# A change to a kernel

A Trainium2 kernel in raw Bass. Each change is traced through the code before it is run; then its result is given, and at the end why.

## The inputs

From the reference program:

~~~python
D_MODEL = 1024
BATCH = 1
SEQ = 512
DEPTH = 2
DEC_BATCH = 8
DEC_SEQ = 8
PAST_LEN = 2048
PAGE_SIZE = 128
D_MIX = D_MODEL
RET_HEADS = 4
RET_DK = D_MIX // 2 // RET_HEADS
RET_DV = RET_DK
RET_WIDTH = RET_HEADS * RET_DV
RET_CHUNK = 128
MLA_HEADS = 4
MLA_NOPE = 128
MLA_ROPE = 64
MLA_DV = (D_MIX - RET_WIDTH) // MLA_HEADS
MLA_WIDTH = MLA_HEADS * MLA_DV
Q_RANK = 384
KV_RANK = 256
MLA_SCALE = (MLA_NOPE + MLA_ROPE) ** -0.5
ATTN_BLOCK = 128
ROPE_BASE = 10000.0
EPS = 1e-6
GN_EPS = 1e-5
NEG_INF = -1e30
IN_COLS = 2 * RET_HEADS * RET_DK + 2 * RET_WIDTH + Q_RANK + KV_RANK + MLA_ROPE + MLA_WIDTH
kernel_name = "hymba_retention_mla_decode_step"
_drawn_inputs = setup_inputs
def setup_inputs(seed: int = 0) -> dict:
    key = jax.random.key(seed)
    ks = jax.random.split(key, 24)
    f32 = jnp.float32
    n_pages = PAST_LEN // PAGE_SIZE
    n_used = DEC_BATCH * n_pages
    n_pool = n_used + n_used // 4
    def nrm(k, shape, scale):
        return jax.random.normal(k, shape, f32) * scale
    def gain(k, n):
        return 1.0 + 0.02 * jax.random.normal(k, (DEPTH, n), f32)
    page_table = jax.random.permutation(ks[0], n_pool)[:n_used].reshape(DEC_BATCH, n_pages).astype(jnp.int32)
    return {
        "x_prompt": nrm(ks[1], (BATCH, SEQ, D_MODEL), 1.0),
        "x_sample": nrm(ks[2], (DEC_BATCH, DEC_SEQ, D_MODEL), 1.0),
        "cache_ckv": nrm(ks[3], (DEPTH, n_pool, PAGE_SIZE, KV_RANK), 1.0),
        "cache_kpe": nrm(ks[4], (DEPTH, n_pool, PAGE_SIZE, MLA_ROPE), 1.0),
        "state_ret": nrm(ks[5], (DEPTH, DEC_BATCH, RET_HEADS, RET_DK, RET_DV), 0.5),
        "page_table": page_table,
        "norm_w": gain(ks[6], D_MODEL),
        "w_in": nrm(ks[7], (DEPTH, D_MODEL, IN_COLS), D_MODEL ** -0.5),
        "q_a_norm_w": gain(ks[8], Q_RANK),
        "w_qb": nrm(ks[9], (DEPTH, Q_RANK, MLA_HEADS * (MLA_NOPE + MLA_ROPE)), Q_RANK ** -0.5),
        "qn_w": gain(ks[10], MLA_NOPE),
        "qp_w": gain(ks[11], MLA_ROPE),
        "kv_a_norm_w": gain(ks[12], KV_RANK),
        "kp_w": gain(ks[13], MLA_ROPE),
        "w_kb": nrm(ks[14], (DEPTH, KV_RANK, MLA_HEADS * MLA_NOPE), KV_RANK ** -0.5),
        "kn_w": gain(ks[15], MLA_NOPE),
        "w_vb": nrm(ks[16], (DEPTH, KV_RANK, MLA_HEADS * MLA_DV), KV_RANK ** -0.5),
        "ret_gn_w": gain(ks[17], RET_WIDTH),
        "w_out": nrm(ks[18], (DEPTH, D_MIX, D_MODEL), D_MIX ** -0.5),
    }
def setup_inputs(seed=0):
    import zlib
    import numpy as np
    out = dict(_drawn_inputs(seed))
    spreads = {}
    factors = {'cache_ckv': 2.788,
     'cache_kpe': 5.388,
     'q_a_norm_w': 8.0,
     'qn_w': 8.0,
     'qp_w': 8.0,
     'kv_a_norm_w': 2.865,
     'kp_w': 2.754,
     'kn_w': 8.0,
     'ret_gn_w': 4.887}
    for name, (base, spread) in spreads.items():
        noise = np.random.default_rng([zlib.crc32(name.encode()), seed]).standard_normal(out[name].shape)
        drawn = base * np.exp(spread * noise) if base else spread * noise
        out[name] = __import__('jax').numpy.asarray(drawn.astype(out[name].dtype))
    for name, factor in factors.items():
        out[name] = (out[name] * factor).astype(out[name].dtype)
    return out
~~~

## The kernel

This version passes the check below. Parts that the changes do not touch are left out, as marked.

~~~python
import numpy as np
import concourse.bass as bass
from concourse import mybir
from concourse.alu_op_type import AluOpType as ALU
FP32 = mybir.dt.float32
FP32R = mybir.dt.float32r
INT32 = mybir.dt.int32
ACT = mybir.ActivationFunctionType
AX = mybir.AxisListType
P = 128
DEPTH, D, SEQ = 2, 1024, 512
NB, NT = 8, 8
PAGE, NPAGE, POOL = 128, 16, 160
H, DK = 4, 128
ROPE, QR, KVR = 64, 384, 256
# ... lines 16 to 20 left out
KC = KVR // P
QC = QR // P
HW = H * DK
# ... lines 24 to 34 left out
PAIRS = NPAGE // 2
HALF = NPAGE // 2
QUARTERS = 4
QPAGES = NPAGE // QUARTERS
KT = NPAGE + 1
HQ = H * NT
# ... lines 41 to 44 left out
def constants():
# ... lines 46 to 72 left out
    parts = [("ident", np.eye(P)), ("neg_half", np.full((P, 1), -0.5)), ("fold", fold), ("pick", pick), ("ones", np.ones((P, P))), ("causal", causal), ("future", future),
# ... lines 74 to 76 left out
    at, place_of, cols = 0, {}, []
# ... lines 78 to 84 left out
def build(nc, x_prompt, x_sample, cache_ckv, cache_kpe, state_ret, page_table, norm_w, w_in, q_a_norm_w,
# ... lines 86 to 100 left out
    ident, ones, neg_half = const_view("ident"), const_view("ones"), const_view("neg_half")
# ... lines 102 to 133 left out
    KP_AT = S0_AT - 4 * NPAGE * ROPE
    HT_AT = END - 2 * 4 * DC * SEQ
    at = [HT_AT]
    hT_lo = place("hT_lo", [P, DC, SEQ], FP32R, at)
    hT_hi = place("hT_hi", [P, DC, SEQ], FP32R, at)
    at = [A0]
# ... lines 140 to 144 left out
    for par in range(2):
        w_hi.append(place(f"w_hi{par}", [P, DC, GW], FP32R, at))
        w_lo.append(place(f"w_lo{par}", [P, DC, GW], FP32R, at))
# ... lines 148 to 151 left out
    at = [NORM_AT]
# ... lines 153 to 159 left out
    at = [A0]
# ... lines 161 to 202 left out
    S = place("S", [P, H, DK], FP32, at)
# ... lines 204 to 221 left out
    at = [QT_AT]
# ... lines 223 to 225 left out
    at = [D0]
    assert NPAGE * KVR <= H * NB * DK
    ckv = [nc.alloc_sbuf_tensor_at("ckv0", [P, NPAGE, KVR], FP32, offset=S0_AT),
           place("ckv1", [P, NPAGE, KVR], FP32, at)]
    kp = [nc.alloc_sbuf_tensor_at("kp0", [P, NPAGE, ROPE], FP32, offset=KP_AT),
# ... lines 231 to 240 left out
    at = [W1_AT]
    cT_hi = place("cT_hi", [P, 2, 2 * KC, P], FP32R, at)
    cT_lo = place("cT_lo", [P, 2, 2 * KC, P], FP32R, at)
    ksq = place("ksq", [P, 2, 2, HQ + HW], FP32, at)
    nope = place("nope", [P, 2, NPAGE, HQ], FP32, at)
    rot = place("rot", [P, 2, NPAGE, HQ], FP32, at)
    kpT = place("kpT", [P, 2, P], FP32, at)
    assert at[0] <= W_END, (at[0], W_END)
    at = [W_END]
# ... lines 250 to 253 left out
    ps = nc.alloc_psum_tensor("ps", [P, 8, 512], FP32)
    layer_sems = []
    def sem(name, per_layer=True):
        s = nc.alloc_semaphore(name)
        if per_layer:
            layer_sems.append(s)
        return s
    NBLK = H * S_TILE
    TURN_AFTER = (-1, 1, 4, 8, 11)
    BANK = (1, 2, 3, 4, 6)
    X_BANKS = (0, 5, 7)
    Y_BANKS = (0, 5)
    OUT_ORDER = [(0, 0), (0, 1), (0, 2), (0, 3), (1, 0), (0, S_TILE), (1, 1), (1, 2), (1, 3), (1, S_TILE)] \
        + [(2, t) for t in range(TILES)]
    NTH = {gt: i + 1 for i, gt in enumerate(OUT_ORDER)}
    N_OUT = len(OUT_ORDER)
    LAST_TILES = (0, 1, 2, S_TILE, 3)
    def nth(g, t, L):
# ... lines 272 to 277 stand in the diff
    N_PAIR = NB * PAIRS
    W_PAR = (None, 1, 0)
    W0_AT_PAIR = (0, 2, 3)
    def mix_tile(k):
        return S_TILE if k == 0 else k - 1
    engines = ("tensor", "scalar", "vector", "gpsimd")
    fresh = sem("layer_counts_cleared", False)
    ident_in, const_in, pages_in = sem("identity_in", False), sem("const_in", False), sem("pages_in", False)
    x_in = [sem(f"x_in{t}", False) for t in range(TILES)]
    norm_in, norm_turned, norm_ok = sem("norm_w_in", False), sem("norm_w_turned", False), sem("norm_w_ready", False)
    wsmall_in, xold_in, s0_in, wout0_in, wout1_in = (sem(n) for n in
        ("wsmall_in", "xold_in", "s0_in", "wout0_in", "wout1_in"))
    raw_in = [sem(f"raw_in{k}") for k in range(4)]
    page_in = [sem(f"page_in{k}") for k in range(2 * QUARTERS)]
    out_done, state_out, x_out = sem("out_done"), sem("state_out"), sem("x_out", False)
    cleared = sem("cleared", False)
# ... lines 294 to 320 left out
    sc_ps, sc_max, p_ok, pT_ps, pT_kept, po_ps, po_ok = (sem(n) for n in
        ("attn_scores_in_psum", "attn_max_ready", "attn_probs_ready", "attn_probs_turned",
         "attn_probs_kept", "attn_out_in_psum", "attn_y_ready"))
    c_turned, c_hi_ok, c_lo_ok, kp_turned, kpT_ok, kk_ps, kk_sq, kk_kept, kk_ss, kk_rs = (sem(n) for n in
        ("page_latents_turned", "page_hi_kept", "page_lo_kept", "page_kpe_turned", "page_kpe_kept",
         "page_keys_in_psum", "page_keys_squared", "page_scores_kept", "page_keys_summed", "page_inv_root"))
    qs_ok, rp_ps, rp_kept, ds_ok, m1_ok, m1_turned, m2_ok, mb_ps, sh_ok, pr_ok = (sem(n) for n in
        ("sequence_queries_beside_w", "rotary_scores_in_psum", "rotary_scores_kept", "half_scores_ready",
         "max_over_tiles", "max_turned", "max_diagonal", "max_spread", "scores_shifted", "probs_ready"))
    den_ok, den_ps, pv_ps, pv_all, on_ok, ot_ps, pv_ok = (sem(n) for n in
        ("denominators_summed", "denominators_turned", "latents_attended_a_quarter", "latents_attended", "latents_divided",
         "attended_turned", "attended_kept"))
    dy_ps = sem("decode_v_in_psum")
    z_s_moved, out_s_moved = sem("z_sample_lo_moved"), sem("out_sample_lo_moved")
    y_ready, y_turned, y_hi, y_lo, out_ps, x_new = (sem(n) for n in
        ("y_ready", "y_turned", "y_hi_kept", "y_lo_kept", "out_in_psum", "x_new_ready"))
    running_sems = [out_done, state_out, wsmall_in, xold_in, wout0_in, wout1_in, w_hi_ok, w_lo_ok,
                    c_turned, c_hi_ok, c_lo_ok, kp_turned, kpT_ok, kk_ps, kk_sq, kk_kept, kk_ss, kk_rs,
                    qs_ok, rp_ps, rp_kept, ds_ok, m1_ok, m1_turned, m2_ok, mb_ps, sh_ok, pr_ok,
                    den_ok, den_ps, pv_ps, pv_all, on_ok, ot_ps, pv_ok, dy_ps,
                    y_ready, y_turned, y_hi, y_lo, out_ps, x_new, out_s_moved] + raw_in + page_in
    OUTS = 8
    X_OUTS = 6
# ... lines 344 to 349 stand in the diff
    def _(sp):
        yp_t = y_prompt[0].rearrange("(t p) d -> p t d", p=P)
        ys_t = y_sample.rearrange("b t d -> (b t) d")
        w_in_t = w_in.rearrange("l (c p) n -> l p c n", p=P)
        w_out_t = w_out.rearrange("l (c p) n -> l p c n", p=P)
        def spread(dst, src, l, n, done):
            row = src[l:l + 1, :] if isinstance(l, int) else src[bass.ds(l, 1), :]
            sp.dma_start(dst, row.to_broadcast((P, n))).then_inc(done, 16)
        def load_w_in(l):
            for k in range(4):
                sp.dma_start(raw[:, k, :, :], w_in_t[l][:, 2 * k:2 * k + 2, 0:GW]).then_inc(raw_in[k], 16)
        def load_small(l):
            spread(gn_b[:, :], ret_gn_w, l, HW, wsmall_in)
            spread(qa_b[:, :], q_a_norm_w, l, QR, wsmall_in)
            spread(kva_b[:, :], kv_a_norm_w, l, KVR, wsmall_in)
            spread(qp_b[:, :], qp_w, l, ROPE, wsmall_in)
# ... lines 366 to 381 left out
        for L in range(DEPTH):
# ... lines 383 to 410 left out
            def load_page(seq, b, n):
                v = sp.value_load(pages[0:1, seq * NPAGE + n:seq * NPAGE + n + 1] if isinstance(seq, int)
                                  else pages[0:1, bass.ds(seq * NPAGE + n, 1)], min_val=0, max_val=POOL - 1)
# ... lines 414 to 416 left out
            def load_seq(seq, b, wait, quarters=range(QUARTERS)):
                for k in quarters:
                    numbers = [load_page(seq, b, k * QPAGES + n) for n in range(QPAGES)]
                    if wait is not None:
                        sp.wait_ge(pv_ps, (wait + L * NB) * QUARTERS + (k + 1))
                    for n, v in enumerate(numbers):
                        sp.dma_start(kp[b][:, k * QPAGES + n, :], kpe_rows[bass.ds(v, 1), :, :]
                                     .rearrange("l p k -> (l p) k")).then_inc(page_in[QUARTERS * b + k], 16)
                        sp.dma_start(ckv[b][:, k * QPAGES + n, :], ckv_rows[bass.ds(v, 1), :, :]
                                     .rearrange("l p k -> (l p) k")).then_inc(page_in[QUARTERS * b + k], 16)
# ... lines 427 to 435 left out
            sp.wait_ge(po_ok, NBLK)
# ... lines 437 to 464 left out
            def store(g):
                cols = slice(OG[g], OG[g + 1])
# ... lines 467 to 487 left out
    def _(pe):
        def product(out, lhs, rhs, first, last):
            (a_hi, a_lo), (b_hi, b_lo) = lhs, rhs
            pe.matmul(out, a_hi, b_hi, start=first, stop=False)
            pe.matmul(out, a_hi, b_lo, start=False, stop=False)
            return pe.matmul(out, a_lo, b_hi, start=False, stop=last)
        def tile_products(out, t, w_h, w_l, chunks=range(DC), w0=None):
            for c in chunks:
# ... lines 496 to 500 left out
                else:
                    rows_t = slice(t * P, (t + 1) * P)
# ... lines 503 to 511 left out
        for L in range(DEPTH):
            def x_turn(t, l=L):
# ... lines 514 to 516 left out
                elif l == 0:
# ... lines 518 to 521 left out
                for half in range(2):
                    u = 2 * t + half
                    if u >= 3:
                        pe.wait_ge(x_lo, u - 2)
                    for c in range(4):
                        m = pe.transpose(ps[:, X_BANKS[u % 3], c * P:c * P + n], zc(t, c0 + (4 * half + c) * P, P),
                                         ident[0:n, 0:n])
# ... lines 529 to 543 left out
            if L == 0:
                x_turn(0)
                pe.wait_ge(norm_in, 16)
                pe.transpose(ps[:, 6, 0:DEPTH * DC], norm8[:, :], ident[0:DEPTH * DC, 0:DEPTH * DC])\
# ... lines 548 to 557 left out
            def latents(t):
# ... lines 559 to 564 left out
                for c in range(KC):
                    pe.transpose(ps[:, 0, c * P:c * P + n], zc(t, C_C + c * P, P), ident[0:n, 0:n])
                pe.transpose(ps[0:ROPE, 0, KC * P:KC * P + n], kpe[0:n, t, :], ident[0:n, 0:n])
                for c in range(QC):
                    m = pe.transpose(ps[:, 1, c * P:c * P + n], zc(t, C_QL + c * P, P), ident[0:n, 0:n])
# ... lines 570 to 581 left out
            def q_project(t):
# ... lines 583 to 587 left out
                for half in range(2):
                    for c in range(QC):
                        cols = slice(half * w, (half + 1) * w)
                        m = product(ps[0:n, half, 0:w], (ql_hi[:, t % 2, c, 0:n], ql_lo(t)[:, c, 0:n]),
# ... lines 592 to 604 left out
            def k_turn(t):
                pe.wait_ge(k_ok, t + 1)
                for h in range(H):
                    m = pe.transpose(ps[:, 2, h * P:(h + 1) * P], kn[:, h, :], ident)
                m.then_inc(k_turned, 1)
            def q_turn(t):
# ... lines 611 to 614 left out
                for h in range(H):
                    m = pe.transpose(ps[:, 5, h * P:h * P + n], qn[0:n, h, :], ident[0:n, 0:n])
                m.then_inc(q_turned, 1)
            def qp_turn(t):
# ... lines 619 to 624 left out
                for h in range(H):
                    m = pe.transpose(ps[0:ROPE, 2, h * P:h * P + n], qp[0:n, 1, h, :], ident[0:n, 0:n])
                m.then_inc(qp_turned, 1)
            def turn_wkb():
                pe.wait_ge(z_kept, (NG - 1) * TILES + S_TILE)
                for h in range(H):
                    for c in range(KC):
                        n = h * KC + c
                        m = pe.transpose(ps[:, 3 + n // 4, (n % 4) * P:(n % 4 + 1) * P],
                                         wkb[:, c, h * DK:(h + 1) * DK], ident)
# ... lines 635 to 655 left out
            def ret_turn(k):
# ... lines 657 to 666 left out
                for j in range(2 * H):
                    m = pe.transpose(ps[:, 6 + j // H, (j % H) * P:(j % H) * P + n], zc(t, j * DK, DK),
                                     ident[0:n, 0:n])
# ... lines 670 to 677 left out
            def step_read():
                pe.wait_ge(s0_in, 16 * H)
                pe.wait_ge(a_ok, 1)
                for half in range(2):
                    for h in range(H):
                        for g in range(GROUPS):
                            m = pe.matmul(ps[g * HQ:(g + 1) * HQ, 6 + half, h * DK:(h + 1) * DK],
                                          qkT[:, h, half * HQ:(half + 1) * HQ], S0[:, h, half * GROUPS + g, :],
                                          start=True, stop=True)
                m.then_inc(qs_ps, 1)
            def step_update(h):
# ... lines 689 to 692 left out
                for half in range(2):
                    toks = slice(half * HQ, (half + 1) * HQ)
                    m = pe.matmul(ps[:, 6 + half, :], z[toks, S_TILE, HW + h * DK:HW + (h + 1) * DK],
                                  vm[toks, :, :].rearrange("p b e -> p (b e)"), start=True, stop=True)
                m.then_inc(up_ps, 1)
            def ret_out(k):
# ... lines 699 to 705 left out
                if k == 0:
                    for half in range(2):
                        pe.matmul(ps[half * HQ:(half + 1) * HQ, 7, :], pick, read[:, half, :], start=True, stop=False)
# ... lines 709 to 720 left out
            def scores(n):
# ... lines 722 to 729 left out
                if n >= 2:
                    pe.wait_ge(po_ok, n - 1)
                keys = (i + 1) * P
                pe.matmul(ps[:, 3 + n % 2, 0:keys], qnT[:, i % 2, h, :], knT[:, h, 0:keys], start=True, stop=False)
                pe.matmul(ps[:, 3 + n % 2, 0:keys], qpT[:, i % 2, h, :], kpeT[:, 0:keys],
                          start=False, stop=True).then_inc(sc_ps, 1)
            def turn_probs(n):
# ... lines 737 to 743 left out
                for j in range(i + 1):
                    m = pe.transpose(ps[:, 5, j * P:(j + 1) * P], pr[:, n % 2, j * P:(j + 1) * P], ident)
# ... lines 746 to 755 left out
            S1 = L * NB
            def first_pages():
                pe.wait_ge(page_in[0], (1 + L * (NB // 2)) * (2 * QPAGES * 16))
                pe.wait_ge(s_ok, S_TILE)
                for j in range(2):
                    for c in range(KC):
                        m = pe.transpose(ps[:, 6, (2 * j + c) * P:(2 * j + c + 1) * P],
                                         ckv[0][:, j, c * P:(c + 1) * P], ident)
                m.then_inc(c_turned, 1)
            def first_rotary_keys():
                pe.wait_ge(r_norm, TILES)
                pe.transpose(ps[:, 7, 0:P], kp[0][:, 0:2, :].rearrange("p n k -> p (n k)"), ident)\
                    .then_inc(kp_turned, 1)
# ... lines 769 to 858 left out
            ret_turn(S_TILE)
            scores(13)
            ret_scores(S_TILE)
            turn_probs(12)
            ret_out(S_TILE)
            turn_probs(13)
            attend(12)
            attend(13)
            scores(14)
            scores(15)
            new_scores()
            turn_probs(14)
            first_pages()
            turn_probs(15)
            first_rotary_keys()
# ... lines 874 to 892 stand in the diff
                    pe.wait_ge(qs_ok, seq + 1)
                pe.wait_ge(c_lo_ok, n + 1)
                for j in tiles:
                    if not (first and q == 0):
                        pe.wait_ge(kk_kept, n * 2 + (j - 1))
                    elif j == 1:
                        pe.wait_ge(po_ok, NBLK)
                    for c in range(KC):
                        a = (cT_hi[:, par, 2 * j + c, :], cT_lo[:, par, 2 * j + c, :])
                        for k, (x, w) in enumerate(((a[0], wq_hi), (a[0], wq_lo), (a[1], wq_hi))):
                            for side in range(2):
                                w0 = b * HQ + side * CUT
                                m = pe.matmul(ps[:, 1 + 2 * j + side, 0:CUT], x, w[:, c, w0:w0 + CUT],
                                              start=c == 0 and k == 0, stop=c == KC - 1 and k == 2)
# ... lines 907 to 916 stand in the diff
            def tail_max_turn(s):
                pe.wait_ge(m1_ok, s + 1)
                pe.transpose(ps[:, 7, O_MT:O_MT + P], m1[:, :], ident).then_inc(m1_turned, 1)
            def tail_max_spread(s):
                pe.wait_ge(m2_ok, s + 1)
                pe.matmul(ps[:, 7, O_MB:O_MB + HQ], ones, mdiag[:, :], start=True, stop=True)\
                    .then_inc(mb_ps, 1)
            def tail_attend(s, b):
                pe.wait_ge(pr_ok, s + 1)
                for n in range(NPAGE):
                    g = n % GROUPS
                    m = pe.matmul(ps[g * HQ:(g + 1) * HQ, 7, O_PV:O_PV + KVR], Pr[:, b, n, :], ckv[b][:, n, :],
                                  start=n < GROUPS, stop=False)
                    if n % QPAGES == QPAGES - 1:
                        m.then_inc(pv_ps, 1)
                w = KVR // GROUPS
                for g in range(GROUPS):
                    cols = slice(g * w, (g + 1) * w)
                    pe.matmul(ps[g * HQ:(g + 1) * HQ, 7, O_PV + g * w:O_PV + (g + 1) * w], Pr[:, b, NPAGE, :],
                              c_new[:, cols], start=False, stop=True)
            def tail_den(s):
                pe.wait_ge(den_ok, s + 1)
                pe.matmul(ps[:, 7, O_DEN:O_DEN + 1], den[:, :, :].rearrange("p g c -> p (g c)"), ones[:, 0:1],
                          start=True, stop=True)\
                    .then_inc(den_ps, 1)
            def tail_turn(s):
                pe.wait_ge(on_ok, s + 1)
                for c in range(KC):
                    o = P + HQ + KVR + 16 + c * HQ
                    m = pe.matmul(ps[:, 7, o:o + HQ], on_s[:, c * P:(c + 1) * P], fold, start=True, stop=True)
                m.then_inc(ot_ps, 1)
# ... lines 948 to 964 stand in the diff
                        if q == 4:
                            tail_attend(seq - 1, 1 - b)
                        if q == 5:
                            tail_den(seq - 1)
                        if q == 6:
                            tail_turn(seq - 1)
            def y_turn(t):
                n = rows(t)
                if t == S_TILE:
                    pe.wait_ge(y_ready, L + 1)
# ... lines 975 to 983 stand in the diff
                    for c in range(4):
                        m = pe.transpose(ps[:, Y_BANKS[half], c * P:c * P + n], zc(t, c0 + c * P, P), ident[0:n, 0:n])
                    m.then_inc(y_turned, 1)
            def out_chunks(g, t, chunks):
                n_cols = OG[g + 1] - OG[g]
                if g == 0:
                    w_h, w_l = w0_hi, w0_lo
                else:
                    w_h, w_l = w_hi[W_PAR[g]], w_lo[W_PAR[g]]
                return tile_products(ps[:, BANK[t], 0:n_cols], t, lambda c: w_h[:, c, 0:n_cols],
                                     lambda c: w_l[:, c, 0:n_cols], chunks)
            def out_begin(g, t):
                if g == 0:
                    if t == 0:
                        pe.wait_ge(w_lo_ok, N_W * L + 4 * (NG + 1))
                    pe.wait_ge(y_lo, N_Y * L + 2 * (t + 1))
# ... lines 1000 to 1008 stand in the diff
                    pe.wait_ge(x_new, N_OUT * L + NTH[g - 1, t])
                out_chunks(g, t, range(DC // 2))
            def out_end(g, t):
                out_chunks(g, t, range(DC // 2, DC)).then_inc(out_ps, 1)
            def out_product(g, t):
                out_begin(g, t)
                out_end(g, t)
            def decoded_values():
                pe.wait_ge(pv_ok, NB * (L + 1))
                pe.wait_ge(wvb_again, 16 * (L + 1))
                for h in range(H):
                    for c in range(KC):
                        m = pe.matmul(ps[0:ST, 7, h * DK:(h + 1) * DK], olat[:, c, h, :],
                                      wvb[:, c, h * DK:(h + 1) * DK], start=c == 0, stop=c == KC - 1)
                m.then_inc(dy_ps, 1)
            sequence(S1, 0, 1, 1, True, False)
            with pe.Fori(1, NB // 2) as i:
                sequence(i * 2 + (S1 - 1), 1, i, i + 1, False, False)
                sequence(i * 2 + S1, 0, i + 1, i + 1, False, False)
            last = S1 + NB - 1
            sequence(last, 1, NB // 2, None, False, True)
# ... lines 1030 to 1033 left out
            tail_max_turn(last)
            out_end(0, 1)
            tail_max_spread(last)
            y_turn(3)
            out_begin(0, 2)
            tail_attend(last, 1)
            out_end(0, 2)
            tail_den(last)
            out_begin(0, 3)
            tail_turn(last)
# ... lines 1044 to 1061 left out
    def _(act):
        def keep_hi(t, banks, turned, n0, kept, scale, halves=range(2)):
            n = rows(t)
            for half in halves:
                u = 2 * t + half
                act.wait_ge(turned, n0 + u + 1)
                cs = slice(4 * half, 4 * half + 4)
                act.activation(hT_s[:, cs, 0:ST] if t == S_TILE else hT_hi[:, cs, t * P:t * P + n],
                               ps[:, banks[u % len(banks)], :].rearrange("p (c n) -> p c n", c=4)[:, :, 0:n],
                               ACT.Copy, scale=scale).then_inc(kept, 1)
        act.wait_ge(cleared, 1)
        act.activation(stat[:, 47:48], stat[:, 47:48], ACT.Copy)
        for L in range(DEPTH):
# ... lines 1075 to 1084 left out
            def split(g, chunks=range(4)):
                for k in chunks:
# ... lines 1087 to 1091 left out
                    for j in range(2):
                        c = 2 * k + j
                        m = act.activation(w_hi[(g + L) % 2][:, c, :], raw[:, k, j, :], ACT.Copy,
                                           scale=normT[:, L * DC + c:L * DC + c + 1])
                    m.then_inc(w_hi_ok, 1)
            def move_z(g):
                act.wait_ge(z_in_psum, TILES * g + TILES)
                act.activation(z[0:ST, S_TILE, g * GW:(g + 1) * GW], ps[ST:P, BANK[S_TILE], 0:GW], ACT.Copy)\
                    .then_inc(z_s_moved, 1)
            if L == 0:
                keep_x_hi(0, (0,))
                act.wait_ge(norm_turned, 1)
                act.activation(normT[:, :], ps[:, 6, 0:DEPTH * DC], ACT.Copy).then_inc(norm_ok, 1)
# ... lines 1105 to 1132 left out
            def split_keys():
                act.wait_ge(wsmall_in, 16 * SMALL * (L + 1))
                act.activation(wq_hi[:, :, HQ:HQ + HW], wkb[:, :, :], ACT.Copy).then_inc(wkb_hi_ok, 1)
# ... lines 1136 to 1140 left out
            def split_projections():
                act.wait_ge(w_lo_ok, N_W * L + 4 * NG)
                act.activation(wvb_hi[:, :, :], wvb[:, :, :], ACT.Copy).then_inc(pw_hi, 1)
                act.wait_ge(gr_ok, TILES)
                for c in range(QC):
                    act.activation(wqb_hi[c][:, :], wqb[:, c, :], ACT.Copy).then_inc(pw_hi, 1)
# ... lines 1147 to 1163 left out
            def keep_wkbT():
                act.wait_ge(wkbT_ps, 1)
                act.activation(wkbT[:, :, :].rearrange("p h (c k) -> p (h c k)", c=KC),
                               ps[:, 3:5, :].rearrange("p b n -> p (b n)"), ACT.Copy).then_inc(wkbT_kept, 1)
# ... lines 1168 to 1174 left out
            def keep_latents(t):
# ... lines 1176 to 1180 left out
                act.activation(ql_hi[:, t % 2, :, 0:n],
                               ps[:, 1, 0:QC * P].rearrange("p (c n) -> p c n", c=QC)[:, :, 0:n],
                               ACT.Copy).then_inc(lat_kept, 1)
                act.activation(cl_hi[:, t % 2, :, 0:n],
                               ps[:, 0, 0:KC * P].rearrange("p (c n) -> p c n", c=KC)[:, :, 0:n],
                               ACT.Copy).then_inc(lat_kept, 1)
                act.activation(kpeT[0:ROPE, t * P:t * P + n], ps[0:ROPE, 0, KC * P:KC * P + n], ACT.Copy)\
                    .then_inc(lat_kept, 1)
            def keep_v(t):
                act.wait_ge(v_ps, t + 1)
                act.activation(V[:, t, :], ps[:, 2, :], ACT.Copy).then_inc(v_kept, 1)
# ... lines 1192 to 1205 left out
            def keep_k(t):
                act.wait_ge(k_turned, t + 1)
                act.activation(knT[:, :, t * P:(t + 1) * P],
                               ps[:, 2, :].rearrange("p (h n) -> p h n", h=H), ACT.Copy).then_inc(k_kept, 1)
            def keep_q(t):
# ... lines 1211 to 1214 left out
                act.activation(qnT[:, t % 2, :, 0:n],
                               ps[:, 5, :].rearrange("p (h n) -> p h n", h=H)[:, :, 0:n],
                               ACT.Copy, scale=qkn_w[:, 0:1]).then_inc(q_kept, 1)
            def keep_qp(t):
# ... lines 1219 to 1221 left out
                if t == S_TILE:
                    act.wait_ge(pads_ok, 1)
                    for half in range(2):
                        m = act.activation(qp_s[half * ROPE:(half + 1) * ROPE, :, half, :, :].rearrange("p b h q -> p h b q"),
                                           src.rearrange("p h (b q) -> p h b q", b=NB), ACT.Copy)
                    m.then_inc(qp_kept, 1)
                else:
                    if t >= 2:
                        act.wait_ge(sc_ps, H * (t - 1))
                    act.activation(qpT[0:ROPE, t % 2, :, 0:n], src, ACT.Copy).then_inc(qp_kept, 1)
            def keep_absorbed():
                act.wait_ge(absorb_ps, 1)
                for c in range(KC):
                    act.activation(qt32[:, c, :, :, :].rearrange("p b h q -> p h b q"),
                                   ps[:, 2, c * H * ST:(c + 1) * H * ST].rearrange("p (h b q) -> p h b q", h=H, b=NB),
                                   ACT.Copy).then_inc(absorb_kept, 1)
                act.drain()
                act.activation(qt_hi[:, :, :, :, :].rearrange("p c b h q -> p (c b h q)"),
                               qt32[:, :, :, :, :].rearrange("p c b h q -> p (c b h q)"), ACT.Copy)\
                    .then_inc(absorb_kept, 1)
            def ret_keep(k):
# ... lines 1243 to 1246 left out
                act.activation(qkT[:, :, 0:n], ps[:, 6:8, :].rearrange("p b (h n) -> p (b h) n", h=H)[:, :, 0:n],
                               ACT.Copy).then_inc(r_kept, 1)
            def keep_read():
                act.wait_ge(qs_ps, 1)
                act.activation(read[:, :, :], ps[:, 6:8, :], ACT.Copy).then_inc(qs_kept, 1)
            def step_scale(h):
                act.wait_ge(up_ok, h + 1)
                act.activation(S0[:, h, :, :], S0[:, h, :, :], ACT.Copy, scale=float(np.exp(NT * np.float64(LOG_G[h]))))\
# ... lines 1255 to 1264 left out
            def keep_probs(n):
# ... lines 1266 to 1269 left out
                act.activation(prT[:, n % 2, 0:(i + 1) * P], ps[:, 5, 0:(i + 1) * P], ACT.Copy).then_inc(pT_kept, 1)
            S1 = L * NB
            def first_pages_hi():
                act.wait_ge(c_turned, S1 * PAIRS + 1)
                act.activation(cT_hi[:, 0, :, :].rearrange("p a n -> p (a n)"), ps[:, 6, :], ACT.Copy)\
                    .then_inc(c_hi_ok, 1)
            def keep_first_rotary_keys():
                act.wait_ge(kp_turned, S1 * PAIRS + 1)
                act.activation(kpT[:, 0, :], ps[:, 7, 0:P], ACT.Copy).then_inc(kpT_ok, 1)
# ... lines 1279 to 1348 left out
            keep_probs(11)
            keep_qp(S_TILE)
            keep_q(S_TILE)
            ret_keep(S_TILE)
            probs(12)
            keep_absorbed()
            keep_probs(12)
            probs(13)
            keep_probs(13)
            probs(14)
            probs(15)
            keep_probs(14)
            first_pages_hi()
            keep_probs(15)
            keep_first_rotary_keys()
            def keep_pair(n, q, first):
# ... lines 1365 to 1375 stand in the diff
                    act.wait_ge(kk_ss, n - 1)
                for j in range(2):
                    act.wait_ge(kk_ps, n * 2 + (j + 1))
                    act.activation(ksq[:, q % 2, j, :].rearrange("p (s c) -> p s c", s=2),
                                   ps[:, 1 + 2 * j:3 + 2 * j, 0:CUT], ACT.Square).then_inc(kk_sq, 1)
# ... lines 1381 to 1387 stand in the diff
                act.activation(Pr[:, b, :, :], Ssc[:, b, :, :], ACT.Exp).then_inc(pr_ok, 1)
            def split_out(g, chunks=range(4)):
                n = OG[g + 1] - OG[g]
                for k in chunks:
                    if k == 0 and g == 0:
                        act.wait_ge(wout0_in, 16 * 4 * (L + 1))
                    if k == 0 and g == 1:
                        act.wait_ge(wout1_in, 16 * 4 * (L + 1))
                        act.wait_ge(ds_ok, 2 * NB * (L + 1))
                    if g == 2:
                        if k == 0:
                            act.wait_ge(dy_ps, L + 1)
                        act.wait_ge(raw_in[k], 16 * (N_RAW * L + NG + 1))
                    src = (wout0[:, k, :, :], wout1[:, k, :, :], raw[:, k, :, 0:n])[g]
                    dst = w0_hi if g == 0 else w_hi[W_PAR[g]]
                    act.activation(dst[:, 2 * k:2 * k + 2, 0:n], src, ACT.Copy).then_inc(w_hi_ok, 1)
            def move_out(g, L):
# ... lines 1405 to 1408 left out
                act.activation(out_s[:, 0:n_cols], ps[ST:P, BANK[S_TILE], 0:n_cols], ACT.Copy).then_inc(out_s_moved, 1)
            def keep_y_hi(t):
                keep_hi(t, Y_BANKS, y_turned, N_Y * L, y_hi, 0.5)
            def sequence(seq, b, first, last):
                for q in range(PAIRS):
                    n = seq * PAIRS + q
                    if q + 1 < PAIRS or not last:
                        keep_pair(n + 1, (q + 1) % PAIRS, first and q == 0)
                    if q == 0 and not first:
                        act.wait_ge(ds_ok, seq * 2 - 1)
                    if last and q + 1 == PAIRS:
                        keep_y_hi(0)
                    square_pair(n, seq, b, q, first and q < 2)
                    if q == 3 and not first:
                        tail_exp(seq - 1, 1 - b)
                    if first and q == 7:
                        split_out(0, (0,))
                    if last and q in W0_AT_PAIR:
                        split_out(0, (W0_AT_PAIR.index(q) + 1,))
            sequence(S1, 0, True, False)
            with act.Fori(1, NB // 2) as i:
                sequence(i * 2 + (S1 - 1), 1, False, False)
                sequence(i * 2 + S1, 0, False, False)
            last = S1 + NB - 1
            sequence(last, 1, False, True)
# ... lines 1434 to 1436 left out
            tail_exp(last, 1)
# ... lines 1438 to 1445 left out
    def _(dve):
        def keep_lo(t, banks, turned, hi, n0, kept, scale, halves=range(2)):
            n = rows(t)
            for half in halves:
                u = 2 * t + half
                dve.wait_ge(turned, n0 + u + 1)
                dve.wait_ge(hi, n0 + u + 1)
                cs = slice(4 * half, 4 * half + 4)
# ... lines 1454 to 1463 left out
        for L in range(DEPTH):
# ... lines 1465 to 1579 left out
            half = ROPE // 2
            def latents(t):
# ... lines 1582 to 1588 left out
                for k, name in enumerate(("cos_a", "sin_a")):
                    tab = const_view(name)[0:n, t * half:(t + 1) * half].rearrange("p (o k) -> p o k", o=1)
                    dve.tensor_tensor(kpe_t[0:n, k, t, :].rearrange("p (a k) -> p a k", a=2), kz,
                                      tab.to_broadcast((n, 2, half)), ALU.mult)
                dve.drain()
                dve.tensor_tensor(kpe[0:n, t, 0:half], kpe_t[0:n, 0, t, 0:half], kpe_t[0:n, 1, t, half:ROPE], ALU.subtract)
                dve.tensor_tensor(kpe[0:n, t, half:ROPE], kpe_t[0:n, 0, t, half:ROPE], kpe_t[0:n, 1, t, 0:half], ALU.add)
# ... lines 1596 to 1726 left out
            def attn_out(n):
# ... lines 1728 to 1732 left out
                dve.scalar_tensor_tensor(out=y, in0=ps[:, 3 + n % 2, 0:DK], scalar=mx[:, n, 3:4], in1=y,
                                         op0=ALU.mult, op1=ALU.mult).then_inc(po_ok, 1)
            S1 = L * NB
            def beside_w(seq, b):
                c0 = b * (HQ + HW)
                for dst, src in ((wq_hi, qt_hi), (wq_lo, qt_lo)):
                    m = dve.tensor_copy(dst[:, :, c0:c0 + HQ],
                                        src[:, :, bass.ds(seq - S1, 1), :, :].rearrange("p c b h q -> p c (b h q)")
                                        .bitcast(FP32))
                m.then_inc(qs_ok, 1)
            def first_queries():
                dve.drain()
                beside_w(S1, 0)
            def first_pages_lo():
                dve.wait_ge(c_hi_ok, S1 * PAIRS + 1)
                dve.tensor_tensor(cT_lo[:, 0, :, :].rearrange("p a n -> p (a n)"), ps[:, 6, :],
                                  cT_hi[:, 0, :, :].rearrange("p a n -> p (a n)").bitcast(FP32),
                                  ALU.subtract).then_inc(c_lo_ok, 1)
# ... lines 1751 to 1838 left out
            attn_out(12)
            first_queries()
            attn_out(13)
            ret_state(S_TILE)
            attn_max(14)
            attn_max(15)
            ret_norm(S_TILE)
            new_scores_out()
            first_pages_lo()
            attn_out(14)
            attn_out(15)
            for b in range(2):
                dve.memset(Ssc[ST:P, b, NPAGE, :], NEG)
            dve.memset(m1[:, HQ:P], 0.0)
            dve.memset(mdiag[:, :], 0.0)
            dve.drain()
# ... lines 1855 to 1862 stand in the diff
                hs, k = divmod(q, PAIRS // 2)
                c0 = HQ * (1 - b)
                dve.tensor_reduce(kss[:, hs, 2 * k:2 * k + 2, :],
                                  ksq[:, q % 2, :, c0:c0 + HW].rearrange("p j (h k) -> p j h k", h=H),
                                  AX.X, ALU.add).then_inc(kk_ss, 1)
            def half_scores(s, b, hs):
                dve.wait_ge(rp_kept, s * PAIRS + (hs + 1) * (PAIRS // 2))
                dve.wait_ge(kk_rs, s * PAIRS + (hs + 1) * (PAIRS // 2))
                half = slice(hs * HALF, (hs + 1) * HALF)
                dve.tensor_tensor(Tn[:, :, :].rearrange("p n (h q) -> p n h q", h=H),
                                  nope[:, b, half, :].rearrange("p n (h q) -> p n h q", h=H),
                                  krs[:, hs, :, :].rearrange("p n (h o) -> p n h o", o=1).to_broadcast((P, HALF, H, NT)),
                                  ALU.mult)
                dve.drain()
                dve.tensor_tensor(Ssc[:, b, half, :], rot[:, b, half, :], Tn[:, :, :], ALU.add).then_inc(ds_ok, 1)
                dve.drain()
            def tail_max(s, b):
                src = s_new[0:ST, bass.ds(s - S1, 1), :, :].rearrange("p b h q -> p (b h q)")
# ... lines 1881 to 1884 left out
            def tail_diag(s):
# ... lines 1886 to 1888 left out
                dve.tensor_scalar(mdiag[0:HQ, :], ident[0:HQ, 0:HQ], m2[:, 0:1], None, ALU.mult).then_inc(m2_ok, 1)
# ... lines 1890 to 1906 left out
            def tail_keep(s):
                dve.wait_ge(ot_ps, s + 1)
                for c in range(KC):
                    o = P + HQ + KVR + 16 + c * HQ
                    m = dve.tensor_copy(olat[:, c, :, bass.ds((s - S1) * NT, NT)],
# ... lines 1912 to 1937 left out
            def sequence(seq, b, first, last):
                for q in range(PAIRS):
                    n = seq * PAIRS + q
                    if q + 1 < PAIRS or not last:
                        keep_pair(n + 1, (q + 1) % PAIRS, False)
                    if not first:
                        if q == 2:
                            tail_diag(seq - 1)
                        if q == 3:
                            tail_shift(seq - 1, 1 - b)
                        if q == 6:
                            tail_divide(seq - 1)
                        if q == 7:
                            tail_keep(seq - 1)
                    if q == 1 and not first:
                        half_scores(seq - 1, 1 - b, 1)
                        tail_max(seq - 1, 1 - b)
                    if first and q == 7:
                        split_out(0, (0,))
                    if last and q in W0_AT_PAIR:
                        split_out(0, (W0_AT_PAIR.index(q) + 1,))
                    if last and q + 1 == PAIRS:
                        keep_y_lo(0)
                    sum_pair(n, b, q)
                    if q == 4:
                        half_scores(seq, b, 0)
                        if not first:
                            tail_den(seq - 1, 1 - b)
                    if q == 5 and not last:
                        beside_w(seq + 1, 1 - b)
            sequence(S1, 0, True, False)
            with dve.Fori(1, NB // 2) as i:
                sequence(i * 2 + (S1 - 1), 1, False, False)
                sequence(i * 2 + S1, 0, False, False)
            last = S1 + NB - 1
            sequence(last, 1, False, True)
            keep_y_lo(1)
            half_scores(last, 1, 1)
            tail_max(last, 1)
            keep_y_lo(2)
            tail_diag(last)
            tail_shift(last, 1)
            keep_y_lo(3)
            tail_den(last, 1)
# ... lines 1982 to 1985 left out
            tail_divide(last)
            x_add(0, 2, L)
            tail_keep(last)
# ... lines 1989 to 2003 left out
    def _(pool):
# ... lines 2005 to 2016 left out
        for L in range(DEPTH):
# ... lines 2018 to 2046 left out
            for t in range(TILES):
                pool.wait_ge(lat_sq, 3 * (t + 1))
                for k, w in enumerate((QR, KVR, ROPE)):
                    c = slice(8 * k + t, 8 * k + t + 1)
# ... lines 2051 to 2062 left out
            def rope_q(t):
                n = rows(t)
                half = ROPE // 2
# ... lines 2066 to 2069 left out
                for k, name in enumerate(("cos_a", "sin_a")):
                    tab = const_view(name)[0:n, t * half:(t + 1) * half].rearrange("p (o k) -> p o k", o=1)
                    pool.tensor_tensor(qp[0:n, 1 + k, :, :].rearrange("p h (a k) -> p (h a) k", a=2), q0,
                                       tab.to_broadcast((n, 2 * H, half)), ALU.mult)
                pool.drain()
                c, s = qp[0:n, 1, :, :], qp[0:n, 2, :, :]
                pool.tensor_tensor(c[:, :, 0:half], c[:, :, 0:half], s[:, :, half:ROPE], ALU.subtract)
                pool.tensor_tensor(c[:, :, half:ROPE], c[:, :, half:ROPE], s[:, :, 0:half], ALU.add)\
# ... lines 2078 to 2143 left out
            S1 = L * NB
# ... lines 2145 to 2147 left out
            def pair_norms(n, s, q, first):
                hs, k = divmod(q, PAIRS // 2)
                c = slice(2 * k, 2 * k + 2)
# ... lines 2151 to 2156 left out
                if k == 0 and not first:
# ... lines 2158 to 2160 left out
            for s in range(2):
                for q in range(PAIRS):
                    pair_norms((S1 + s) * PAIRS + q, S1 + s, q, s == 0)
            with pool.Fori(1, NB // 2) as i:
                for k in range(2):
                    for q in range(PAIRS):
                        pair_norms((i * 2 + (S1 + k)) * PAIRS + q, i * 2 + (S1 + k), q, False)
# ... lines 2168 to 2186 left out
~~~

## The check

Each version is built for the chip and then run in the instruction-level simulator with its race detector on. The run must end, and the outputs must be finite and agree with the reference within bounds. A version can fail by a data race, a semaphore race, a deadlock, NaN or inf, wrong values, a read of memory that it has not written, or a refusal by the build. The simulator fills memory that was never written with NaN and refuses most reads of bytes that still belong to an earlier tile. The race detector takes semaphore waits and drains, with what follows from them, as order. Queue order serves between TensorE's matmuls and transposes, except in the row-tile case below; on another engine it does not order a compute instruction's write after an earlier compute instruction's read, whatever the distance. It also counts as data races, when nothing orders them, two engines on one PSUM bank and 32-partition quadrant, reads included; two matmuls from different row tiles of one tiling mode into one bank and quadrant; and two Pool instructions in which different Q7 cores both read or both write the same 16 partitions, the cores being counted from each operand's start partition. A wait on an engine's compute instruction covers its earlier compute instructions. Most reads of SBUF or PSUM bytes last written under another tensor's name are refused, padding included.

## Change 1, to the kernel above

~~~diff
--- before.py
+++ after.py
@@ -272,6 +272,10 @@
         if g == 2 and L + 1 == DEPTH:
             return N_OUT - TILES + 1 + LAST_TILES.index(t)
         return NTH[g, t]
+    C_BANKS = (5, 6)
+    KP_BANK = 0
+    ROT_BANK, ROT_COL = 4, (HQ + HW) // 2
+    HALF_P = P // 2
     N_W = 4 * (NG + 3)
     N_RAW = NG + 1
     N_Y = 2 * TILES
@@ -344,6 +348,12 @@
     SMALL = 10
     block_cm = nc.Block()
     block = block_cm.__enter__()
+    def by_half(c, par):
+        return c[:, par, :, :].rearrange("p a (s n) -> p s a n", s=2)
+    def turned_latents(pair):
+        w = 2 * KC * HALF_P
+        return ps[:, C_BANKS[0]:C_BANKS[1] + 1, pair * w:(pair + 1) * w]\
+            .rearrange("p s (a n) -> p s a n", n=HALF_P)
     def zc(t, c0, n):
         return z[0:rows(t), t, c0:c0 + n]
     @block.sync
@@ -874,19 +884,33 @@
             attend(14)
             attend(15)
             CUT = (HQ + HW) // 2
-            def turn_pair(n, b, q, use):
-                if q % (QPAGES // 2) == 0:
-                    pe.wait_ge(page_in[QUARTERS * b + q // (QPAGES // 2)],
-                               (use + L * (NB // 2)) * (2 * QPAGES * 16))
-                pe.wait_ge(c_lo_ok, n)
+            def turn_kpe(b, k, pair):
+                p0 = k * QPAGES + 2 * pair
+                return pe.transpose(ps[:, KP_BANK, pair * P:(pair + 1) * P],
+                                    kp[b][:, p0:p0 + 2, :].rearrange("p n k -> p (n k)"), ident)
+            def turn_latents(b, k, pair):
                 for j in range(2):
                     for c in range(KC):
-                        m = pe.transpose(ps[:, 0, (2 * j + c) * P:(2 * j + c + 1) * P],
-                                         ckv[b][:, 2 * q + j, c * P:(c + 1) * P], ident)
-                m.then_inc(c_turned, 1)
+                        at = ((pair * 2 + j) * KC + c) * HALF_P
+                        for half in range(2):
+                            keys = slice(half * HALF_P, (half + 1) * HALF_P)
+                            m = pe.transpose(ps[:, C_BANKS[half], at:at + HALF_P],
+                                             ckv[b][keys, k * QPAGES + 2 * pair + j, c * P:(c + 1) * P],
+                                             ident[keys, keys])
+                return m
+            def turn_second_pair():
+                pe.wait_ge(c_lo_ok, S1 * PAIRS + 1)
+                pe.wait_ge(kpT_ok, S1 * PAIRS + 1)
+                turn_kpe(0, 0, 1).then_inc(kp_turned, 1)
+                turn_latents(0, 0, 1).then_inc(c_turned, 1)
+            def turn_quarter(n, b, k, use):
+                pe.wait_ge(page_in[QUARTERS * b + k], (use + L * (NB // 2)) * (2 * QPAGES * 16))
+                pe.wait_ge(c_lo_ok, n)
                 pe.wait_ge(kpT_ok, n)
-                pe.transpose(ps[:, 5, 0:P], kp[b][:, 2 * q:2 * q + 2, :].rearrange("p n k -> p (n k)"), ident)\
-                    .then_inc(kp_turned, 1)
+                turn_kpe(b, k, 0)
+                turn_kpe(b, k, 1).then_inc(kp_turned, 2)
+                turn_latents(b, k, 0)
+                turn_latents(b, k, 1).then_inc(c_turned, 2)
             def pair_keys(n, seq, b, q, first, tiles):
                 par = q % 2
                 if q == 0:
@@ -907,10 +931,12 @@
                     m.then_inc(kk_ps, 1)
             def pair_rotary(n, seq, b, q, first):
                 par = q % 2
-                if not (first and q == 0):
+                if first and q == 0:
+                    pe.wait_ge(po_ok, NBLK)
+                else:
                     pe.wait_ge(rp_kept, n)
                 pe.wait_ge(kpT_ok, n + 1)
-                pe.matmul(ps[:, 6, 0:2 * HQ], kpT[:, par, :],
+                pe.matmul(ps[:, ROT_BANK, ROT_COL:ROT_COL + 2 * HQ], kpT[:, par, :],
                           qp_s[:, bass.ds(seq - S1, 1), :, :, :].rearrange("p b j h q -> p (b j h q)"),
                           start=True, stop=True).then_inc(rp_ps, 1)
             O_MT, O_MB, O_PV, O_DEN, O_T = 0, P, P + HQ, P + HQ + KVR, P + HQ + KVR + 1
@@ -948,17 +974,19 @@
             def sequence(seq, b, use, next_use, first, last):
                 for q in range(PAIRS):
                     n = seq * PAIRS + q
-                    if q + 1 < PAIRS:
-                        turn_pair(n + 1, b, q + 1, use)
-                    elif not last:
-                        turn_pair(n + 1, 1 - b, 0, next_use)
+                    if first and q == 0:
+                        turn_second_pair()
+                    if q % 2 and q + 1 < PAIRS:
+                        turn_quarter(n + 1, b, (q + 1) // 2, use)
+                    elif q % 2 and not last:
+                        turn_quarter(n + 1, 1 - b, 0, next_use)
                     if last and q + 1 == PAIRS:
                         y_turn(0)
                     pair_keys(n, seq, b, q, first, (0,))
                     if q == 2 and not first:
                         tail_max_turn(seq - 1)
+                    pair_rotary(n, seq, b, q, first)
                     pair_keys(n, seq, b, q, first, (1,))
-                    pair_rotary(n, seq, b, q, first)
                     if not first:
                         if q == 2:
                             tail_max_spread(seq - 1)
@@ -975,9 +1003,9 @@
                 for half in range(2):
                     u = 2 * t + half
                     if u == 0:
+                        pe.wait_ge(kpT_ok, N_PAIR * (L + 1))
+                    elif u == 1:
                         pe.wait_ge(c_lo_ok, N_PAIR * (L + 1))
-                    elif u == 1:
-                        pe.wait_ge(kpT_ok, N_PAIR * (L + 1))
                     else:
                         pe.wait_ge(y_lo, N_Y * L + u - 1)
                     c0 = C_GA if half else C_GR
@@ -1000,9 +1028,9 @@
                     if t < 2:
                         pe.wait_ge(kk_kept, 2 * N_PAIR * (L + 1) - 1)
                     elif t < S_TILE:
-                        pe.wait_ge(kk_kept, 2 * N_PAIR * (L + 1))
+                        pe.wait_ge(rp_kept, N_PAIR * (L + 1))
                     else:
-                        pe.wait_ge(rp_kept, N_PAIR * (L + 1))
+                        pe.wait_ge(c_lo_ok, N_PAIR * (L + 1))
                 else:
                     if t == 0:
                         pe.wait_ge(w_lo_ok, N_W * L + 4 * (NG + g + 1))
@@ -1365,11 +1393,12 @@
                 par = q % 2
                 act.wait_ge(c_turned, n + 1)
                 if not first:
-                    act.wait_ge(rp_ps, n - 1)
-                act.activation(cT_hi[:, par, :, :].rearrange("p a n -> p (a n)"), ps[:, 0, :], ACT.Copy)\
-                    .then_inc(c_hi_ok, 1)
+                    act.wait_ge(kk_ps, n * 2 - 2)
+                if par:
+                    act.wait_ge(c_lo_ok, n)
+                act.activation(by_half(cT_hi, par), turned_latents(par), ACT.Copy).then_inc(c_hi_ok, 1)
                 act.wait_ge(kp_turned, n + 1)
-                act.activation(kpT[:, par, :], ps[:, 5, 0:P], ACT.Copy).then_inc(kpT_ok, 1)
+                act.activation(kpT[:, par, :], ps[:, KP_BANK, par * P:(par + 1) * P], ACT.Copy).then_inc(kpT_ok, 1)
             def square_pair(n, seq, b, q, first):
                 CUT = (HQ + HW) // 2
                 if not first:
@@ -1381,7 +1410,7 @@
                     src = ps[:, 1 + 2 * j, 0:HQ] if b == 0 else ps[:, 2 + 2 * j, CUT - HQ:CUT]
                     act.activation(nope[:, b, 2 * q + j, :], src, ACT.Copy).then_inc(kk_kept, 1)
                 act.wait_ge(rp_ps, n + 1)
-                act.activation(rot[:, b, 2 * q:2 * q + 2, :].rearrange("p n c -> p (n c)"), ps[:, 6, 0:2 * HQ],
+                act.activation(rot[:, b, 2 * q:2 * q + 2, :].rearrange("p n c -> p (n c)"), ps[:, ROT_BANK, ROT_COL:ROT_COL + 2 * HQ],
                                ACT.Copy).then_inc(rp_kept, 1)
             def tail_exp(s, b):
                 act.wait_ge(sh_ok, s + 1)
@@ -1855,8 +1884,7 @@
             def keep_pair(n, q, first):
                 par = q % 2
                 dve.wait_ge(c_hi_ok, n + 1)
-                dve.tensor_tensor(cT_lo[:, par, :, :].rearrange("p a n -> p (a n)"), ps[:, 0, :],
-                                  cT_hi[:, par, :, :].rearrange("p a n -> p (a n)").bitcast(FP32),
+                dve.tensor_tensor(by_half(cT_lo, par), turned_latents(par), by_half(cT_hi, par).bitcast(FP32),
                                   ALU.subtract).then_inc(c_lo_ok, 1)
             def sum_pair(n, b, q):
                 dve.wait_ge(kk_sq, n * 2 + 2)
~~~

### Trace

1. The diff, hunk by hunk.
- Constants: `C_BANKS = (5, 6)`, `KP_BANK = 0`, `ROT_BANK, ROT_COL = 4, 272`, `HALF_P = 64`.
- Views `by_half` (of `cT_hi`, `cT_lo`) and `turned_latents` (banks 5 and 6, `w = 256`).
- PE: `turn_pair` is replaced by `turn_kpe` (bank 0), `turn_latents` (banks 5/6, 64-row halves), `turn_second_pair` and `turn_quarter`; `c_turned` and `kp_turned` gain increments of 2.
- `pair_rotary`: the output moves from bank 6 to bank 4, columns 272..335; a first-trip wait on `po_ok`.
- PE `sequence`: turns on odd q; `pair_rotary` moves before `pair_keys(..., (1,))`.
- `y_turn`: the `kpT_ok` and `c_lo_ok` waits are swapped.
- `out_begin`: waits become `rp_kept`, `c_lo_ok`.
- ACT `keep_pair`: waits on `kk_ps`, `c_lo_ok`; reads banks 5/6 and 0.
- ACT `square_pair`: `rot` is read from bank 4.
- DVE `keep_pair`: reads banks 5/6.

2. Shapes and tiles. `ckv[b][keys, page, c*P:(c+1)*P]` is [64, 128], its transpose [128, 64]. `at` runs 0, 64, ..., 448, ending at column 512, one bank. `turned_latents(pair)` is [p, s=2, a=4, n=64], and `a = 2j + c` agrees with `by_half`. Half 0 reads partitions 0..63, half 1 reads 64..127 with `ident[keys, keys]` at the same start: two row tiles. Half 0 always writes bank 5 and half 1 bank 6, so these two row tiles never share a bank. Where `turn_latents` follows `first_pages` (full array, bank 6), `c_lo_ok >= S1*PAIRS + 1` stands between them. Is a partition-64 transpose legal? The Trainium skill, TensorE: Matmul & The Clock Gate, allows tile rows at 0/32/64/96 matching the operands' start.

3. Counts, L = 0. `c_turned`: 1 after `first_pages`, 2 after `turn_second_pair`, then 4 at q=1, 6 at q=3, 8 at q=5, 10 at q=7 (quarter 0 of the next sequence). ACT waits for m+1 for pair m: pair 2 waits 3, met by the jump to 4, made on the last transpose. The last sequence skips q=7, total 64 = `N_PAIR`. The value 3 is never held, but only one increment crosses it. `page_in` index `QUARTERS*b + k` and value are those of the old code for k = 1..3 and the next k = 0; pair 1 lies in quarter 0, awaited in `first_pages`.

4. Banks 5/6 between PE, ACT, DVE. `turn_quarter(n+1)` waits `c_lo_ok >= n+1`, so DVE has read pairs 0..n, and that read followed `c_hi_ok`. At q=1: waits 2, pairs 0 and 1 consumed. ACT on pair 3 (par 1) waits `c_lo_ok >= 3`, DVE's read of pair 2, so the two engines are apart. ACT on pair 4 follows `c_turned`, behind `c_lo_ok >= 4`. For bank 5 in `turn_second_pair`: `keep_probs(15)` precedes `keep_first_rotary_keys`, whose `kpT_ok` is awaited. Closed.

5. Bank 0. Only ACT reads it; `turn_quarter` waits `kpT_ok >= n+1`, covering the reads of both column halves. Earlier users of bank 0 before the first `turn_kpe` are partly in lines left out.

6. `cT` and `kpT` reuse. ACT for pair m waits `kk_ps >= 2m - 2`, the second increment of `pair_keys(m-2)`. That instruction now follows `pair_rotary(m-2)` on TensorE, so `kpT[par]` is free too. DVE's `cT_lo` write follows through `c_hi_ok`. Cycle check at q=1: PE needs `c_lo_ok >= 2`, which ACT and DVE produce at their q=0; ACT pair 2 needs `kk_ps >= 2`, made at PE q=0. No cycle.

7. Bank 4, now shared. `pair_keys` j=1 writes banks 3 and 4 (side 0, 1), columns 0..271; `pair_rotary` writes bank 4, columns 272..335. ACT `square_pair(n)` reads, in order: square j=0, `nope` j=0, square j=1 (banks 3, 4), `nope` j=1, then `rot` from bank 4 with `rp_kept`.
Does the rotary write of pair n meet a read of pair n-1? It waits `rp_kept >= n`, ACT's last instruction of `square_pair(n-1)`, which covers the earlier bank-4 reads. Pair 0 waits `po_ok >= NBLK`, covering `attn_out(15)` on bank `3 + 15 % 2 = 4`.
Does the j=1 write of pair n meet the `rot` read of pair n-1? Its own wait is `kk_kept >= 2n`, short of that read, but the earlier TensorE wait `rp_kept >= n` in `pair_rotary(n)` holds the queue first.
Does the `rot` read of pair n meet the j=1 write of pair n? ACT has already waited `kk_ps >= 2n + 2`. Does the j=0 square touch bank 4? `1:3` is banks 1, 2 only.

8. Written-bits in bank 4. The rotary matmul is `start=True, stop=True`. The j=1 side-1 group then starts with `start=True`. The Trainium skill, PSUM — Partial Sum Buffer, states that this clears bits over the bank but leaves data, readable by ScalarE. The rotary result survives, nothing accumulates onto it, and no start falls inside the open group. Both are full-row matmuls, so queue order serves.

9. Tail, `y_turn`. `Y_BANKS = (0, 5)`. u=0 writes bank 0 after `kpT_ok >= 64`, u=1 writes bank 5 after `c_lo_ok >= 64`; both match the new users. `y_turn(0)` comes at q=7 of the last sequence; pair 63 is kept by ACT and DVE at their q=6, needing `c_turned >= 64` (PE q=5) and `kk_ps >= 124` (PE q=5). ACT `keep_y_hi(0)` reads bank 5 after `y_turned`, hence after DVE's pair-63 read. No further read of banks 0 or 5 by the pair code remains.

10. Tail, `out_begin(0, t)`, `BANK = (1, 2, 3, 4, 6)`. t=0,1: `kk_kept >= 127`, unchanged. t=2,3 (banks 3, 4): `rp_kept >= 64`, ACT's last read, covering the `nope` j=1 read as well. The `S_TILE` case, bank 6: `c_lo_ok >= 64`. All reachable totals. For L=1 these semaphores are in `running_sems`, and `S1 = 8` gives 65 in `turn_second_pair`, matching the first-pages count.

11. Bank 6 and bank 7 at the start. `first_pages` writes bank 6 whole; `first_pages_hi` and `first_pages_lo` read it in the old (a n) layout into `cT[:, 0]`, the same bytes as `by_half` names. Bank 7 use is unchanged. ACT `keep_pair(1, first)` has par 1 and waits `c_lo_ok >= 1`, made by `first_pages_lo`. The removed `rp_ps` wait is replaced as in step 6; `rp_ps` is still awaited in `square_pair`.

12. Weighing. No printed line leaves an access unordered, the counts balance, and the layout agrees. The riskiest new access is the sharing of bank 4, closed by `pe.wait_ge(rp_kept, n)` placed before the j=1 matmuls; next are the row-tiled transposes, closed by `C_BANKS[half]`. Remaining risk lies in tiling-mode handling and the jumps of 2. The forecast is a pass.

Verdict before the run: it passes the check (chance of passing: 77 in 100).

### Result

The version passed the check.

## Why change 1 passed

A near version failed with a data race:

~~~text
PsumBankConflict: PSUM bank conflict (core 0): Activation READ(ps) and the earlier DVE READ(ps) both use PSUM bank 5, partitions 0-31, and nothing orders them: the earlier instruction is DVE instruction #406 and engine Activation is only synchronized with DVE instructions through #404.
Prior Instruction I-15308 : DVE TensorTensor wait:S[page_hi_kept]>=3 out=[dt.float32r@cT_lo_140_set:[[1024, 128], [64, 2], [128, 4], [1, 64]]] in=[dt.float32@ps_set+2560:[[4096, 128], [512, 2], [1, 256]], dt.float32@cT_hi_139_set:[[1024, 128], [64, 2], [128, 4], [1, 64]]] op=AluOpType.subtract  update:S[page_lo_kept]++1
[cut]
~~~

From that version to this one:

~~~diff
--- before.py
+++ after.py
@@ -1395,4 +1395,6 @@
                 if not first:
                     act.wait_ge(kk_ps, n * 2 - 2)
+                if par:
+                    act.wait_ge(c_lo_ok, n)
                 act.activation(by_half(cT_hi, par), turned_latents(par), ACT.Copy).then_inc(c_hi_ok, 1)
                 act.wait_ge(kp_turned, n + 1)
~~~

The weakest place is PSUM banks 5 and 6. `turn_quarter` now fills both with two pairs at once and signals `then_inc(c_turned, 2)`. The even pair lies in columns 0..255, the odd pair in 256..511. One jump, 2 to 4, releases ACT for pair 2 and for pair 3.

The rule comes from the check and from the Trainium skill, PSUM — Partial Sum Buffer, which agree: two engines on one bank and quadrant collide, read against read and at disjoint columns too.

The message names the DVE read with `wait:S[page_hi_kept]>=3` at `ps_set+2560` (5 × 512: bank 5, column 0). That is DVE `keep_pair` for pair 2. The ACT instruction is cut off, but the printed code leaves the copy of `turned_latents(par)` for pair 3: the copy of pair 2 precedes that DVE read through `c_hi_ok`, and the copy of pair 4 follows `turn_quarter`'s wait `c_lo_ok >= 4`. Without the added lines it waits only for `c_turned >= 4` and `kk_ps >= 4`, and neither follows DVE's read of pair 2.

`if par: act.wait_ge(c_lo_ok, n)` makes pair 3 wait for `c_lo_ok >= 3`, which that read raises. Even pairs need no such line, since `turn_quarter` waits `c_lo_ok >= n` before it writes. Pair 1 is covered by `turn_second_pair`, which is why pair 3 fails first. In the old kernel `turn_pair` made that wait for every pair it turned, and `c_turned` carried it to ACT. Behaviour on the chip: not run.

The trace in hindsight. Step 4 decided it: "ACT on pair 3 (par 1) waits `c_lo_ok >= 3`" is the line and the pair of the near version's message. Step 12 left that access out of its ranking and put bank 4 first. The recounts hold: `c_turned` 2 + 2 × 31 = 64, `CUT` 272, `kk_ps >= 124`, `kk_kept >= 127`, 65 for L=1.

Step 5 rested on left-out lines for the earlier users of bank 0, and step 10 on the unprinted handling of `running_sems`. The result settles those for the build and the simulator, along with the partition-64 transposes and the increments of 2.

To carry over. When a change lets one semaphore jump release two results that share a PSUM bank, check that each engine's read of the second result is ordered with the other engine's read of the first. Disjoint columns and read-only access do not keep two engines apart on one bank and quadrant.
